# A change to a kernel

A Trainium2 kernel in Tile. Each change is traced through the code before it is run; then its result is given, and at the end why.

## The inputs

From the reference program:

~~~python
D_MODEL = 2048
BATCH = 1
SEQ = 256
DEPTH = 1
GRID_W = 64
HEAD_DIM = 128
NA_HEADS = 8
NA_WIDTH = NA_HEADS * HEAD_DIM
NA_WIN_ROWS = 8
NA_WIN_COLS = 16
DIFF_HEADS = 4
DIFF_QK_DIM = HEAD_DIM
DIFF_V_DIM = 2 * HEAD_DIM
DIFF_QK_WIDTH = DIFF_HEADS * 2 * DIFF_QK_DIM
DIFF_WIDTH = DIFF_HEADS * DIFF_V_DIM
MIX_WIDTH = NA_WIDTH + DIFF_WIDTH
IN_WIDTH = 3 * NA_WIDTH + 2 * DIFF_QK_WIDTH + DIFF_WIDTH
D_FF = -(-8 * D_MODEL // (3 * 256)) * 256
REL_BUCKETS = 32
REL_MAX_DIST = 128
Q_BLOCK = 128
LN_EPS = 1e-5
DEEPNORM_ALPHA = (2.0 * DEPTH) ** 0.25
DEEPNORM_BETA = (8.0 * DEPTH) ** -0.25
kernel_name = "hybrid_natten_diffattn_deepnorm_encoder"
_drawn_inputs = setup_inputs
def setup_inputs(seed: int = 0) -> dict:
    key = jax.random.key(seed)
    ks = jax.random.split(key, 20)
    f32 = jnp.float32
    beta = DEEPNORM_BETA
    col_scale = np.ones((IN_WIDTH,), dtype=np.float32)
    col_scale[2 * NA_WIDTH:3 * NA_WIDTH] = beta
    col_scale[IN_WIDTH - DIFF_WIDTH:] = beta
    w_in = jax.random.normal(ks[1], (DEPTH, D_MODEL, IN_WIDTH), f32) * (D_MODEL ** -0.5) * jnp.asarray(col_scale)
    return {
        'x': jax.random.normal(ks[0], (BATCH, SEQ, D_MODEL), f32),
        'ln_in_g': 1.0 + 0.02 * jax.random.normal(ks[2], (D_MODEL,), f32),
        'ln_in_b': 0.02 * jax.random.normal(ks[3], (D_MODEL,), f32),
        'w_in': w_in,
        'na_rpb': 0.1 * jax.random.normal(ks[4], (DEPTH, NA_HEADS, 2 * NA_WIN_ROWS - 1, 2 * NA_WIN_COLS - 1), f32),
        'lambda_q1': 0.1 * jax.random.normal(ks[5], (DEPTH, DIFF_QK_DIM), f32),
        'lambda_k1': 0.1 * jax.random.normal(ks[6], (DEPTH, DIFF_QK_DIM), f32),
        'lambda_q2': 0.1 * jax.random.normal(ks[7], (DEPTH, DIFF_QK_DIM), f32),
        'lambda_k2': 0.1 * jax.random.normal(ks[8], (DEPTH, DIFF_QK_DIM), f32),
        'diff_subln_g': 1.0 + 0.02 * jax.random.normal(ks[9], (DEPTH, DIFF_V_DIM), f32),
        'rel_bias_table': 0.1 * jax.random.normal(ks[10], (REL_BUCKETS, DIFF_HEADS), f32),
        'w_out': jax.random.normal(ks[11], (DEPTH, MIX_WIDTH, D_MODEL), f32) * (MIX_WIDTH ** -0.5) * beta,
        'ln1_g': 1.0 + 0.02 * jax.random.normal(ks[12], (DEPTH, D_MODEL), f32),
        'ln1_b': 0.02 * jax.random.normal(ks[13], (DEPTH, D_MODEL), f32),
        'w_gate': jax.random.normal(ks[14], (DEPTH, D_MODEL, D_FF), f32) * (D_MODEL ** -0.5) * beta,
        'w_up': jax.random.normal(ks[15], (DEPTH, D_MODEL, D_FF), f32) * (D_MODEL ** -0.5) * beta,
        'w_down': jax.random.normal(ks[16], (DEPTH, D_FF, D_MODEL), f32) * (D_FF ** -0.5) * beta,
        'ln2_g': 1.0 + 0.02 * jax.random.normal(ks[17], (DEPTH, D_MODEL), f32),
        'ln2_b': 0.02 * jax.random.normal(ks[18], (DEPTH, D_MODEL), f32),
    }
def setup_inputs(seed=0):
    import zlib
    import numpy as np
    out = dict(_drawn_inputs(seed))
    spreads = {}
    factors = {'na_rpb': 32.744,
     'lambda_k2': 7.165,
     'diff_subln_g': 22.679,
     'ln1_g': 7.96,
     'ln1_b': 7.7,
     'ln2_g': 7.858,
     'ln2_b': 8.027}
    for name, (base, spread) in spreads.items():
        noise = np.random.default_rng([zlib.crc32(name.encode()), seed]).standard_normal(out[name].shape)
        drawn = base * np.exp(spread * noise) if base else spread * noise
        out[name] = __import__('jax').numpy.asarray(drawn.astype(out[name].dtype))
    for name, factor in factors.items():
        out[name] = (out[name] * factor).astype(out[name].dtype)
    return out
~~~

## The kernel

This version passes the check below. Parts that the changes do not touch are left out, as marked.

~~~python
from contextlib import ExitStack
import numpy as np
import concourse.bass as bass
import concourse.tile as tile
from concourse import mybir
from concourse._compat import with_exitstack
F32 = mybir.dt.float32
F32R = mybir.dt.float32r
AF = mybir.ActivationFunctionType
ALU = mybir.AluOpType
AX = mybir.AxisListType
P = 128
S = 256
D = 2048
KT = D // P
DFF = 5632
NFC = DFF // 512
KF = DFF // P
# ... lines 19 to 21 left out
ALPHA = 2.0 ** 0.25
# ... lines 23 to 25 left out
MASKED = -1e30
ALL = slice(None)
SLACK = 1.6
BACKLOG = 3.0
SPARE = 2
URGENT = 3
# ... lines 32 to 37 stand in the diff
    def __getattr__(self, op):
        def call(*args, **kw):
            result = getattr(self.engine, op)(*args, **kw)
            outs, ins = [], []
            for i, (key, x) in enumerate([("", x) for x in args] + list(kw.items())):
                if hasattr(x, "tensor") and hasattr(x, "ap"):
                    (outs if key in ("out", "accum_out") or (i == 0 and not key) else ins).append(x)
# ... lines 45 to 49 left out
class Timed:
    LATENCY = dict(pe=0.2, act=0.15, dve=0.13, pool=0.1, dma=1.2)
# ... lines 52 to 66 left out
        at = np.array([ap.offset % dims[0][0] if dims[0][0] > 0 else 0])
# ... lines 68 to 72 left out
    def idle(self, *aps):
        return max([float(max(w.max(), r.max())) for w, r, _ in map(self.times, aps)], default=0.0)
    def note(self, name, op, outs, ins):
# ... lines 76 to 88 left out
        else:
            first = str(ins[0].dtype) if ins else ""
# ... lines 91 to 116 left out
class Banks:
    def __init__(self, nc, pool, nm):
        self.nc, self.pool, self.nm = nc, pool, nm
        self.count, self.left, self.passing = 0, [], []
    def settle(self):
        self.left += self.passing
        self.passing = []
    def take(self):
        self.settle()
        t = self.pool.tile([P, 512], F32, tag="acc", name=self.nm("acc"))
        if self.count < 8:
            self.count += 1
        else:
            old = min(self.left, key=lambda b: self.nc.idle(b))
            self.left.remove(old)
            self.nc.follows(t, old)
        return t
    def side(self):
        t = self.take()
        self.passing.append(t)
        return t
    def give(self, t):
        self.left.append(t)
# ... lines 140 to 146 stand in the diff
        self.tasks = []
    def add(self, gen, first=False):
        task = [None, gen]
        self.tasks.insert(0 if first else len(self.tasks), task)
    def advance(self, task):
        try:
            task[0] = next(task[1])
        except StopIteration:
            self.tasks.remove(task)
    def look(self):
        for task in list(self.tasks):
            if task[0] is None:
                self.advance(task)
    def at(self, task):
        engine, aps = task[0]
        when = self.nc.ready(*aps)
        return max(when, self.banks.next_idle()) if engine == "pe" else when
    def elementwise(self, now, backlog):
        for _ in range(4):
            self.look()
            done = False
            for task in list(self.tasks):
# ... lines 169 to 171 left out
                if clock < now + backlog and self.at(task) <= max(clock, now):
                    self.advance(task)
                    done = True
            if not done:
                return
    def best(self):
        self.look()
        stages = [(self.at(t), i) for i, t in enumerate(self.tasks) if t[0] is not None and t[0][0] == "pe"]
        if not stages:
            return None, 1e9
        now = self.nc.clock["pe"]
        for when, i in stages:
            if when + SLACK <= now:
                return self.tasks[i], when
        when, i = min(stages)
        return self.tasks[i], when
    def drain_until(self, cond):
        for _ in range(1000):
# ... lines 190 to 192 left out
            for task in list(self.tasks):
                if task[0] is not None:
                    self.advance(task)
                    break
        raise RuntimeError("side work does not end")
@with_exitstack
def layer_kernel(ctx: ExitStack, tc: tile.TileContext, A: dict, out: bass.AP):
# ... lines 200 to 202 left out
    small = ctx.enter_context(tc.tile_pool(name="small", bufs=4))
    tmp = ctx.enter_context(tc.tile_pool(name="tmp", bufs=2))
    slab = ctx.enter_context(tc.tile_pool(name="slab", bufs=SLOTS))
    dram = ctx.enter_context(tc.tile_pool(name="dram", bufs=1, space=bass.MemoryType.DRAM))
    ps = ctx.enter_context(tc.tile_pool(name="ps", bufs=8, space=bass.MemoryType.PSUM))
    uid = [0]
# ... lines 209 to 226 stand in the diff
        if uses[key] == n:
            leave(*tiles)
    rings = {}
    def ring(tag, bufs, shape=(P, 2, S), dt=F32):
        tiles = rings.setdefault(tag, [])
        tiles.append(tmp.tile(list(shape), dt, tag=tag, name=nm(tag), bufs=bufs))
        if len(tiles) > bufs:
            nc.follows(tiles[-1], tiles[-1 - bufs])
        return tiles[-1]
    banks = Banks(nc, ps, nm)
    bank, acc_bank = banks.side, banks.take
    h = [[slot([P, 1024]) for _ in range(2)] for _ in range(2)]
    def chunk(ts, c):
        return ts[c // 2][:, (c % 2) * 512 : (c % 2) * 512 + 512]
    def load_x(t):
        for c in range(4):
            nc.sync.dma_start(chunk(h[t], c), A["x"][0, t * P : (t + 1) * P, c * 512 : (c + 1) * 512])
    def bcast_vec(ap):
        ts = [slot([P, 1024]) for _ in range(2)]
        for i in range(2):
# ... lines 247 to 255 stand in the diff
    W_U = A["w_up"][0]
    W_D = A["w_down"][0]
    hT, mixT, h1T, mid = {}, {}, {}, {}
    for name, off in (("dq", 3072), ("dk", 4096), ("dv", 5120), ("nq", 0), ("nk", 1024), ("nv", 2048)):
        add_group(name, range(KT), [W_IN[:, off : off + 1024]], hT)
    for n in range(2):
        add_group(("o", n), list(range(8, 16)) + list(range(8)), [W_OUT[:, n * 1024 : (n + 1) * 1024]], mixT)
    def add_f(c):
        add_group(("f", c), range(KT), [W_G[:, c * 512 : (c + 1) * 512], W_U[:, c * 512 : (c + 1) * 512]], h1T)
# ... lines 265 to 275 stand in the diff
    mid_d = dram.tile([NFC * P, 1024], F32, name="mid_d")
# ... lines 277 to 292 stand in the diff
        w = 1024 // len(srcs)
        for i, src in enumerate(srcs):
            nc.sync.dma_start(r[:, i * w : (i + 1) * w], src[k * P : (k + 1) * P, :])
    def split_hi(u):
        wh[u] = slot([P, 1024], F32R)
        nc.scalar.activation(wh[u], raw[u], AF.Copy)
    def split_lo(u):
        wl[u] = slot([P, 1024], F32R)
        nc.vector.tensor_tensor(wl[u], raw[u], wh[u].bitcast(F32), op=ALU.subtract)
    acc = {}
    def tokens(x, t):
        return x[:, t] if len(x.shape) == 3 else x[:, t * P : (t + 1) * P]
    def mm_step(t, u):
        un = units[u]
# ... lines 307 to 309 left out
        xh, xl = un["lhs"][un["k"]]
        xh, xl = tokens(xh, t), tokens(xl, t)
        st, sp = un["first"], un["last"]
        hi, lo = wh[u], wl[u]
        nc.tensor.matmul(a0, xh, hi[:, :512], start=st, stop=False)
        nc.tensor.matmul(a1, xh, hi[:, 512:], start=st, stop=False)
        nc.tensor.matmul(a0, xh, lo[:, :512], start=False, stop=False)
        nc.tensor.matmul(a1, xh, lo[:, 512:], start=False, stop=False)
        nc.tensor.matmul(a0, xl, hi[:, :512], start=False, stop=sp)
        nc.tensor.matmul(a1, xl, hi[:, 512:], start=False, stop=sp)
        if t == 1:
            leave(hi, lo)
            g, k = un["group"], un["k"]
            if k % 4 == 3:
                if g == "nv":
# ... lines 325 to 332 stand in the diff
            acc[t] = [acc_bank() for _ in range(2)]
        for i, a in enumerate(acc[t]):
            nc.tensor.matmul(
                a, lhs[un["k"]], raw[u][:, i * 512 : (i + 1) * 512], start=un["first"], stop=un["last"]
            )
    FFN = 8 * KT
    SG = FFN + KT
    SE = SG + 2 * NSG * KT
# ... lines 341 to 343 left out
    L1 = 5
    L2 = 8
    R0 = 3
    R1 = 8
    AHEAD = 7
    AHEAD_S = 38
    AHEAD_N = 16
    NPRE = 7
    NPRE_S = 11
    stats, mv, rstd = {}, {}, {}
    def ln_chunk(key, c, src):
        if key not in stats:
            stats[key] = small.tile([P, 4, 6], F32, tag="stats", name=nm("stats"))
        nc.vector.bn_stats(stats[key][:, c, :], src)
    def rsqrt(dst, src, mul, post=None):
        nc.gpsimd.tensor_scalar(dst, src, mul, EPS, op0=ALU.mult, op1=ALU.add)
        w = dst.shape[1]
        nc.gpsimd.tensor_tensor(dst, dst, mhalf if w == 1 else mhalf.to_broadcast([P, w]), op=ALU.pow)
        if post is not None:
            nc.gpsimd.tensor_scalar(dst, dst, post, 0.0, op0=ALU.mult, op1=ALU.add)
# ... lines 364 to 372 left out
    def new_T(store, tiles, j):
        hi = slot([P, 4, S], F32R)
        lo = slot([P, 4, S], F32R)
        tiles[j] = (hi, lo)
# ... lines 377 to 383 left out
    side = Side(nc, banks)
    have = {}
    hT_tiles, h1T_tiles, mid_tiles, mixT_tiles = {}, {}, {}, {}
# ... lines 387 to 392 left out
    def ln_side(key, t, g, b, store, tiles, n_whole):
# ... lines 394 to 399 left out
        side.add(apply(), first=True)
        for c in range(4):
# ... lines 402 to 426 left out
            elif t == 0 and 4 * c < n_whole:
# ... lines 428 to 432 left out
                side.add(whole_split(key, c, f, tiles[c]))
            else:
                evac_T(bk, *tiles[c], t)
                have[key, t, c] = 1
    def whole_split(key, c, f, parts):
        return part_split(key, 0, c, f, parts, True)
    def part_split(key, t, c, f, parts, late):
        hi, lo = (x[:, :, t * P : (t + 1) * P] for x in parts)
        while late and (key, 1, 3) not in have:
            yield None
        yield "act", [f]
        nc.scalar.activation(hi, f, AF.Copy)
        yield "dve", [hi]
        nc.vector.tensor_tensor(lo, f, hi.bitcast(F32), op=ALU.subtract)
# ... lines 447 to 453 stand in the diff
            yield None
        yield "dve", [hF[c]]
        ab, cd = hF[c][:, k : k + 2, :P], hF[c][:, k : k + 2, P:]
        if i in SEVEN:
            n = 4
            f = ring("s", 4, (P, 4, P))
            nc.vector.tensor_tensor(f[:, 0], cd[:, 0], ab[:, 0], op=ALU.subtract)
            nc.vector.tensor_tensor(f[:, 3], cd[:, 0], cd[:, 1], op=ALU.subtract)
            nc.vector.tensor_tensor(f[:, 1], cd[:, 1], f[:, 0], op=ALU.subtract)
            nc.vector.tensor_tensor(f[:, 2], ab[:, 1], f[:, 1], op=ALU.subtract)
        else:
            n = 2
            f = ring("s", 4, (P, 4, P))
            nc.vector.tensor_tensor(f[:, :2], ab, cd, op=ALU.subtract)
        used(("hF", c), 4, hF[c])
# ... lines 469 to 476 stand in the diff
            halves.append(None)
        yield "act", [f]
        nc.scalar.activation(parts[:, 0], f, AF.Copy)
        yield "dve", [parts]
        nc.vector.tensor_tensor(parts[:, 1], f, parts[:, 0].bitcast(F32), op=ALU.subtract)
        forms[i] = [(parts[:, 0, m, :], parts[:, 1, m, :]) for m in range(n)]
        have["forms", i] = 1
# ... lines 484 to 589 left out
    def split_out(dst, src):
        hi, lo = dst
        nc.scalar.activation(hi, src, AF.Copy)
        nc.vector.tensor_tensor(lo, src, hi.bitcast(F32), op=ALU.subtract)
    def mm3(out, x, y, start=True, stop=True):
        (xh, xl), (yh, yl) = x, y
        nc.tensor.matmul(out, xh, yh, start=start, stop=False)
        nc.tensor.matmul(out, xh, yl, start=False, stop=False)
        nc.tensor.matmul(out, xl, yh, start=False, stop=stop)
    def cut(parts, *index):
        return tuple(x[index] for x in parts)
    def qk_side(name, t, nat):
        for n in range(2):
# ... lines 603 to 607 left out
            cols = slice(t * P, (t + 1) * P)
# ... lines 609 to 648 left out
    def diff_head(hd):
# ... lines 650 to 700 left out
        for half in range(2):
# ... lines 702 to 710 left out
        hi, lo = mixT_tiles[j]
        for half in range(2):
# ... lines 713 to 733 left out
    def na_head(hd):
# ... lines 735 to 770 left out
        for kt in range(2):
            mm3(
                bk[:, :S],
                cut(vt["nv", kt], ALL, slice(hd * P, (hd + 1) * P)),
# ... lines 775 to 778 left out
        for n in ("nq", "nk"):
            used((n, hd // 4), 4, *qk[n, hd // 4])
        used("nv", NA_H, *vt["nv", 0], *vt["nv", 1])
        j = hd // 4
        if j not in mixT_tiles:
            new_T(mixT, mixT_tiles, j)
        hi, lo = mixT_tiles[j]
# ... lines 786 to 792 stand in the diff
        f = ring("nb", 2, (P, 512))
        nc.scalar.copy(f, bk)
        nc.gpsimd.dma_start(mid_d[c * P : (c + 1) * P, t * 512 : (t + 1) * 512], f)
        have["mid whole", c] = have.get(("mid whole", c), 0) + 1
    def mid_hi(c):
        hi, lo = mid_tiles[c] = slot([P, 2, 4, P], F32R), slot([P, 2, 4, P], F32R)
        nc.scalar.activation(hi, mid_whole[c], AF.Copy)
# ... lines 800 to 806 stand in the diff
    sums = {}
    def op(engine, fn, reads=(), after=(), early=False):
        return dict(engine=engine, fn=fn, reads=reads, after=after, early=early, done=False)
    def one_parts(u):
        def lo():
            split_lo(u)
            leave(raw[u])
        return [op("act", lambda: split_hi(u), lambda: [raw[u]]), op("dve", lo, lambda: [wh[u]], (0,))]
    def seven_parts(u):
        r1, r2 = raw[u], raw[u + 1]
        s = sums[u] = {}
        def t1():
            s["t"] = slot([P, 2, 512])
            nc.vector.tensor_tensor(s["t"][:, 0], r1[:, :512], r1[:, 512:], op=ALU.add)
        def t3():
            nc.vector.tensor_tensor(s["t"][:, 1], r1[:, 512:], r2[:, 512:], op=ALU.add)
        def hi11():
            s["b11"] = slot([P, 2, 512], F32R)
            nc.scalar.activation(s["b11"][:, 0], r1[:, :512], AF.Copy)
        def lo11():
            nc.vector.tensor_tensor(s["b11"][:, 1], r1[:, :512], s["b11"][:, 0].bitcast(F32), op=ALU.subtract)
            leave(r1)
        def hi13():
            s["hi"], s["lo"] = slot([P, 2, 512], F32R), slot([P, 2, 512], F32R)
            nc.scalar.activation(s["hi"], s["t"], AF.Copy)
        def lo13():
            nc.vector.tensor_tensor(s["lo"], s["t"], s["hi"].bitcast(F32), op=ALU.subtract)
        def add(col):
            def to_t():
                nc.gpsimd.dma_start(s["t"][:, 0], r2[:, col * 512 : col * 512 + 512], accum_op=ALU.add)
            return to_t
        def hi(n):
            def f():
                s[n] = slot([P, 2, 512], F32R)
                nc.scalar.activation(s[n][:, 0], s["t"][:, 0], AF.Copy)
            return f
        def lo(n):
            def f():
                nc.vector.tensor_tensor(s[n][:, 1], s["t"][:, 0], s[n][:, 0].bitcast(F32), op=ALU.subtract)
                if n == 4:
                    leave(s["t"], r2)
            return f
        return [
            op("dve", t1, lambda: [r1], (), True),
            op("dve", t3, lambda: [r1, r2], (), True),
            op("act", hi13, lambda: [s["t"]], (0, 1), True),
            op("dve", lo13, lambda: [s["hi"]], (2,), True),
            op("pool", add(1), lambda: [s["lo"]], (3,), True),
            op("act", hi(2), lambda: [s["t"][:, 0]], (4,), True),
            op("dve", lo(2), lambda: [s[2][:, 0]], (5,), True),
            op("pool", add(0), lambda: [s[2][:, 1]], (6,), True),
            op("act", hi(4), lambda: [s["t"][:, 0]], (7,), True),
            op("dve", lo(4), lambda: [s[4][:, 0]], (8,), True),
            op("act", hi11, lambda: [r1]),
            op("dve", lo11, lambda: [s["b11"][:, 0]], (10,)),
            op("act", lambda: split_hi(u + 1), lambda: [r2]),
# ... lines 863 to 878 stand in the diff
            return lambda: (sums[u]["hi"][:, m], sums[u]["lo"][:, m])
# ... lines 880 to 886 stand in the diff
                (1, a_, b11),
                (2, b_, b(1, 0)),
                (3, f(2), b(1, 1)),
                (5, f(3), t13(0)),
# ... lines 891 to 896 stand in the diff
            (2, b_, b(1, 0)),
            (3, f(0), b(0, 1)),
            (3, f(1), b(1, 1)),
            (5, c_, b(0, 1)),
            (5, d_, b(1, 1)),
            (4, c_, b(0, 0)),
            (4, d_, b(1, 0)),
        ]
    q, part, gate = {}, {}, {}
# ... lines 906 to 925 stand in the diff
            nc.vector.tensor_tensor(e[:, 1], q[6], e[:, 0], op=ALU.subtract)
            vw = slot([P, 2, 512])
            nc.vector.tensor_tensor(vw[:, 0], q[7], e[:, 1], op=ALU.add)
            part["tiles"] = e, vw
            part["q1"], part["v"], part["vw"], part["w"] = e[:, 0], e[:, 1], vw[:, 0], vw[:, 1]
            for x in (1, 6, 7):
                banks.give(q.pop(x))
        if stop and m == 2:
            block_end(name, 0, 0, q[2], part["q1"], ALU.add)
            banks.give(q.pop(2))
        elif stop and m == 3:
            nc.vector.tensor_tensor(part["w"], q[3], part["v"], op=ALU.add)
            banks.give(q.pop(3))
        elif stop and m == 5:
            block_end(name, 0, 1, q[5], part["w"], ALU.add)
            block_end(name, 1, 1, q[5], part["vw"], ALU.add)
# ... lines 942 to 949 stand in the diff
            nc.vector.tensor_tensor(y, a, b, op=op)
            nc.scalar.activation(y, y, AF.Silu)
        else:
            y, m = ring("o", 2, (P, 512)), gate[t, half]
            nc.vector.tensor_tensor(y, a, b, op=op)
            nc.vector.tensor_tensor(m, m, y, op=ALU.mult)
            side.add(mid_side(2 * name[1] + half, t, m))
    ln1 = {}
    ln2 = {}
    def group_end(t, name):
        a = acc.pop(t)
# ... lines 961 to 963 left out
    def group_out(t, name, a):
# ... lines 965 to 976 left out
        elif name in ("dv", "nv"):
# ... lines 978 to 981 left out
        elif name[0] == "o":
            n = name[1]
            for i in range(2):
                y = chunk(h[t], 2 * n + i)
                nc.vector.scalar_tensor_tensor(y, y, ALPHA, a[i], op0=ALU.mult, op1=ALU.add)
                ln_chunk(("1", t), 2 * n + i, y)
            if n == 0 and t == 1:
                ln1["g"] = bcast_vec(A["ln1_g"])
                ln1["b"] = bcast_vec(A["ln1_b"])
            if n == 1:
                ln_end(("1", t))
                side.add(ln_side("1", t, ln1["g"], ln1["b"], h1T, h1T_tiles, NF1), first=True)
        elif name[0] == "f":
            c = name[1]
            m = ring("s", 4, (P, 512))
# ... lines 997 to 1015 stand in the diff
        key = ("2", 0)
        ln_end(key)
        for c in range(4):
            y = chunk(h[0], c)
            ln_scale(key, y, chunk(ln2["g"], c))
            ln_shift(key, y, chunk(ln2["b"], c))
            store(0, c)
            yield "dve", []
    def last_finish():
        key = ("2", 1)
        by_pe = [acc_bank() for _ in range(2)]
        for c, bk in enumerate(by_pe):
            nc.tensor.matmul(bk, ident, chunk(ln2["b"], c), start=True, stop=False)
        ln_end(key)
        rows = small.tile([P, P], F32, tag="rows", name="rows", bufs=1)
        nc.scalar.activation(rows, ident, AF.Copy, scale=rstd[key])
        for c, bk in enumerate(by_pe):
# ... lines 1033 to 1037 left out
            ln_shift(key, z, chunk(ln2["b"], 2 + c))
            store(1, 2 + c)
            store(1, c)
    def wanted(t, u, whole):
        g, k = units[u]["group"], units[u]["k"]
        if g[0] == "o":
            return "mix", k
        if g[0] == "d" and isinstance(g, tuple):
            return "mid", k // 4, t
        return "in" if u < FFN else "1", "whole" if whole else t, k // 4
    def possible(t, u, whole):
        return wanted(t, u, whole) in have
    def need(t, u, whole=False):
# ... lines 1051 to 1063 stand in the diff
                continue
            if u < FFN - 40:
# ... lines 1066 to 1111 stand in the diff
        o["done"] = True
    def next_part(coming, near, now):
        for p in coming:
            parts = prepare(*p)
            for o in parts:
                if o["done"] or not (o["early"] or p in near) or not all(parts[i]["done"] for i in o["after"]):
                    continue
                clock = nc.clock[o["engine"]]
                if clock <= now + SPARE and nc.ready(*o["reads"]()) <= max(clock, now):
                    return o
        return None
    class Step:
        def __init__(self, *what):
# ... lines 1125 to 1131 stand in the diff
                self.kind, self.top = "whole" if self.f else "tile", self.u
                self.parts = [] if self.f else [(self.u, False)]
        def load(self):
            nonlocal loaded
            until = self.top + (NPRE_S if self.kind == "product" else NPRE)
            while loaded <= until:
                load(loaded)
                loaded += 1
# ... lines 1140 to 1151 stand in the diff
            self.finish_parts()
            side.drain_until(self.possible)
            if self.kind == "product":
                _, x, w = products(self.u)[self.n]
                return [*x(), *w()]
            un = units[self.u]
            if self.f:
                return [raw[self.u], lhs_whole(self.u)[un["k"]]]
            t = self.t
            return [wh[self.u], wl[self.u], *(tokens(x, t) for x in un["lhs"][un["k"]])]
        def emit(self):
            if self.kind == "product":
                take_product(self.u, self.n)
                return
            if self.f:
                mm_step32(self.t, self.u, lhs_whole(self.u))
            else:
# ... lines 1169 to 1174 stand in the diff
        step.load()
        window = order[i : i + AHEAD_S]
        for s in window[:URGENT]:
            s.finish_parts()
        coming = list(dict.fromkeys(p for s in window for p in s.parts if p[0] in raw and (not p[1] or p[0] + 1 in raw)))
        near = {p for s in window[: AHEAD_N if step.kind == "product" else AHEAD] for p in s.parts}
        for _ in range(8):
            now = nc.clock["pe"]
            side.elementwise(now, BACKLOG)
            o = next_part(coming, near, now)
            while o is not None:
                emit_part(o)
# ... lines 1187 to 1193 stand in the diff
        step.emit()
    last_steps()
_INS = ['x', 'ln_in_g', 'ln_in_b', 'w_in', 'na_rpb', 'lambda_q1', 'lambda_k1', 'lambda_q2', 'lambda_k2',
        'diff_subln_g', 'rel_bias_table', 'w_out', 'ln1_g', 'ln1_b', 'w_gate', 'w_up', 'w_down', 'ln2_g', 'ln2_b']
def _constants():
    limits = [8, 12, 16, 23, 32, 46, 64, 91]
# ... lines 1200 to 1230 left out
~~~

## The check

Each version is built for the chip and then run in the instruction-level simulator with its race detector on. The run must end, and the outputs must be finite and agree with the reference within bounds. A version can fail by a data race, a semaphore race, a deadlock, NaN or inf, wrong values, a read of memory that it has not written, or a refusal by the build. The simulator fills memory that was never written with NaN and refuses most reads of bytes that still belong to an earlier tile. Tile gives a tile its slot at its first write; tiles of one tag take their slots in the order in which the code first writes them, while other ready work may be reordered; a deadlock over slots is found when the kernel is built.

## Change 1, to the kernel above

~~~diff
--- before.py
+++ after.py
@@ -32,6 +32,7 @@
 NSG = 5
 SLOTS = 46
 SEVEN = (0, 2, 4, 6)
+SEVEN_D = (range(0, 22, 2), range(0, 18, 2))
 class Engine:
     def __init__(self, timed, engine, name):
         self.timed, self.engine, self.name = timed, engine, name
@@ -140,7 +141,7 @@
     def next_idle(self):
         if self.count < 8:
             return 0.0
-        return min([self.nc.idle(b) for b in self.left + self.passing], default=0.0)
+        return min([self.nc.idle(b) for b in self.left + self.passing], default=1e9)
 class Side:
     def __init__(self, nc, banks):
         self.nc, self.banks = nc, banks
@@ -209,18 +210,21 @@
     def nm(s):
         uid[0] += 1
         return f"{s}_{uid[0]}"
-    slots = dict(used=0, left=[])
+    taken, left_over = [], []
     def slot(shape, dt=F32):
         t = slab.tile(shape, dt, tag="slab", name=nm("sl"))
-        if slots["used"] < SLOTS:
-            slots["used"] += 1
-        elif slots["left"]:
-            old = min(slots["left"], key=lambda x: nc.idle(x))
-            slots["left"].remove(old)
+        if len(taken) + len(left_over) >= SLOTS and left_over:
+            old = min(left_over, key=lambda x: nc.idle(x))
+            left_over.remove(old)
             nc.follows(t, old)
+        taken.append(t)
         return t
+    def room():
+        return SLOTS - len(taken)
     def leave(*tiles):
-        slots["left"] += tiles
+        for t in tiles:
+            taken.remove(t)
+            left_over.append(t)
     uses = {}
     def used(key, n, *tiles):
         uses[key] = uses.get(key, 0) + 1
@@ -247,9 +251,12 @@
             nc.gpsimd.dma_start(ts[i], ap[:, i * 1024 : (i + 1) * 1024].to_broadcast([P, 1024]))
         return ts
     units = []
-    def add_group(name, ks, srcs, lhs):
+    def add_group(name, ks, srcs, lhs, seven=None):
         for i, k in enumerate(ks):
-            units.append(dict(group=name, k=k, first=i == 0, last=i == len(ks) - 1, srcs=srcs, lhs=lhs))
+            un = dict(group=name, k=k, first=i == 0, last=i == len(ks) - 1, srcs=srcs, lhs=lhs)
+            un["pairs"] = seven is not None
+            un["seven"] = un["pairs"] and k // 2 in seven
+            units.append(un)
     W_IN = A["w_in"][0]
     W_OUT = A["w_out"][0]
     W_G = A["w_gate"][0]
@@ -265,11 +272,11 @@
     add_f(NFC - 1)
     for j in range(NSG):
         for name, w in (("g", W_G), ("u", W_U)):
-            add_group((name, j), range(KT), [w[:, j * 1024 : (j + 1) * 1024]], h1T)
+            add_group((name, j), range(KT), [w[:, j * 1024 : (j + 1) * 1024]], h1T, SEVEN)
     for c in range(2 * NSG, NFC - 1):
         add_f(c)
     for n in range(2):
-        add_group(("d", n), range(KF), [W_D[:, n * 1024 : (n + 1) * 1024]], mid)
+        add_group(("d", n), range(KF), [W_D[:, n * 1024 : (n + 1) * 1024]], mid, SEVEN_D[n])
     U = len(units)
     raw, wh, wl = {}, {}, {}
     h_d = dram.tile([2 * P, D], F32, name="h_d")
@@ -277,16 +284,26 @@
     def load(u):
         if u >= U:
             return
-        if u == U - KF - 10:
+        un = units[u]
+        if un["group"] == ("d", 0) and un["k"] == 24:
             for t in range(2):
                 h[t] = [slot([P, 1024]) for _ in range(2)]
                 for i in range(2):
                     nc.sync.dma_start(h[t][i], h_d[t * P : (t + 1) * P, i * 1024 : (i + 1) * 1024])
-        if units[u]["group"] == ("d", 0) and units[u]["k"] % 4 == 0:
-            c = units[u]["k"] // 4
+        if un["group"] == ("d", 0) and un["k"] % 4 == 0:
+            c = un["k"] // 4
             side.drain_until(lambda: have.get(("mid whole", c), 0) == 2)
             mid_whole[c] = slot([P, 2, 4, P])
             nc.sync.dma_start(mid_whole[c], mid_d[c * P : (c + 1) * P, :])
+        elif un["group"] == ("d", 1) and un["seven"] and un["k"] % 2 == 0:
+            i = un["k"] // 2
+            mid_pair[i] = slot([P, 2, 2, P])
+            nc.sync.dma_start(
+                mid_pair[i],
+                mid_d[i // 2 * P : (i // 2 + 1) * P, :].rearrange("p (a b) -> p a b", b=512)[
+                    :, :, i % 2 * 256 : (i % 2 + 1) * 256
+                ],
+            )
         r = slot([P, 1024])
         raw[u] = r
         k, srcs = units[u]["k"], units[u]["srcs"]
@@ -325,8 +342,6 @@
                     leave(*hT_tiles[k // 4])
                 elif g == ("o", 1):
                     leave(*mixT_tiles[k // 4])
-                elif g == ("d", 1):
-                    leave(*mid_tiles[k // 4])
     def mm_step32(t, u, lhs):
         un = units[u]
         if un["first"]:
@@ -447,7 +462,7 @@
         have[key, t, c] = 1
         if key == "1":
             used(("hF", c), 4, hF[c])
-    hF, forms, halves = {}, {}, []
+    hF, forms, halves, form_slots = {}, {}, [], []
     def more_forms(i):
         c, k = i // 2, 2 * (i % 2)
         while have.get(("hF", c), 0) < 2:
@@ -469,8 +484,10 @@
         f = f[:, :n]
         if n == 4:
             parts = slot([P, 2, n, P], F32R)
+            form_slots.append(parts)
         elif len(halves) % 2 == 0:
             halves.append(slot([P, 2, 2, 2, P], F32R))
+            form_slots.append(halves[-1])
             parts = halves[-1][:, 0]
         else:
             parts = halves[-1][:, 1]
@@ -786,7 +803,7 @@
         nc.scalar.activation(hi[:, hd % 4, :], bk[:, :S], AF.Copy)
         nc.vector.tensor_tensor(lo[:, hd % 4, :], bk[:, :S], hi[:, hd % 4, :].bitcast(F32), op=ALU.subtract)
         have["mix", hd] = 1
-    mid_whole = {}
+    mid_whole, mid_pair = {}, {}
     def mid_side(c, t, m):
         yield "pe", [m]
         bk = pe_transpose4(m)
@@ -800,7 +817,7 @@
     def mid_lo(c):
         hi, lo = mid_tiles[c]
         nc.vector.tensor_tensor(lo, mid_whole[c], hi.bitcast(F32), op=ALU.subtract)
-        leave(mid_whole[c])
+        used(("mid", c), 2 if any(i // 2 == c for i in SEVEN_D[0]) else 1, mid_whole[c])
         for i in range(4):
             mid[4 * c + i] = hi[:, :, i, :], lo[:, :, i, :]
         have["mid", c, 0] = have["mid", c, 1] = 1
@@ -863,16 +880,54 @@
             op("dve", lambda: split_lo(u + 1), lambda: [wh[u + 1]], (12,)),
         ]
     NEEDS = [(10, 11), (12, 13), (12, 13), range(4), range(4), range(7), range(10)]
+    form_tiles = {}
+    def add_mid_parts(u, parts):
+        i = units[u]["k"] // 2
+        c, first = i // 2, units[u]["group"][1] == 0
+        x = mid_whole[c][:, :, i % 2 * 2 : i % 2 * 2 + 2] if first else mid_pair[i]
+        n = len(parts)
+        if first and c not in mid_tiles:
+            parts += [
+                op("act", lambda: mid_hi(c), lambda: [x], (), True),
+                op("dve", lambda: mid_lo(c), lambda: [mid_tiles[c][0]], (n,), True),
+            ]
+            n += 2
+        def total():
+            f = parts[n]["f"] = slot([P, 4, P])
+            nc.vector.tensor_tensor(f[:, 0], x[:, 1, 0], x[:, 0, 0], op=ALU.subtract)
+            nc.vector.tensor_tensor(f[:, 3], x[:, 1, 0], x[:, 1, 1], op=ALU.subtract)
+            nc.vector.tensor_tensor(f[:, 1], x[:, 1, 1], f[:, 0], op=ALU.subtract)
+            nc.vector.tensor_tensor(f[:, 2], x[:, 0, 1], f[:, 1], op=ALU.subtract)
+            if first:
+                used(("mid", c), 2, mid_whole[c])
+            else:
+                leave(mid_pair[i])
+        def hi():
+            form_tiles[u] = slot([P, 2, 4, P], F32R)
+            nc.scalar.activation(form_tiles[u][:, 0], parts[n]["f"], AF.Copy)
+        def lo():
+            g = form_tiles[u]
+            nc.vector.tensor_tensor(g[:, 1], parts[n]["f"], g[:, 0].bitcast(F32), op=ALU.subtract)
+            leave(parts[n]["f"])
+            forms[u] = [(g[:, 0, m, :], g[:, 1, m, :]) for m in range(4)]
+            have["forms", u] = 1
+        parts += [
+            op("dve", total, lambda: [x], (), True),
+            op("act", hi, lambda: [parts[n]["f"]], (n,), True),
+            op("dve", lo, lambda: [form_tiles[u][:, 0]], (n + 1,), True),
+        ]
     def w_block(u, row, col):
         cols = slice(col * 512, col * 512 + 512)
         return wh[u + row][:, cols], wl[u + row][:, cols]
+    def is_down(u):
+        return units[u]["group"][0] == "d" and isinstance(units[u]["group"], tuple)
     def products(u):
         k = units[u]["k"]
         i = k // 2
         def x(row, t):
-            return lambda: tuple(p[:, t * P : (t + 1) * P] for p in h1T[k + row])
+            return lambda: tuple(tokens(p, t) for p in units[u]["lhs"][k + row])
         def f(m):
-            return lambda: forms[i][m]
+            return lambda: forms[u if is_down(u) else i][m]
         def b(row, col):
             return lambda: w_block(u, row, col)
         def t13(m):
@@ -880,7 +935,7 @@
         def t24(n):
             return lambda: (sums[u][n][:, 0], sums[u][n][:, 1])
         a_, b_, c_, d_ = x(0, 0), x(1, 0), x(0, 1), x(1, 1)
-        if i in SEVEN:
+        if units[u]["seven"]:
             def b11():
                 return sums[u]["b11"][:, 0], sums[u]["b11"][:, 1]
             return [
@@ -891,6 +946,17 @@
                 (7, f(0), t13(1)),
                 (6, f(1), t24(2)),
                 (4, d_, t24(4)),
+            ]
+        if is_down(u):
+            return [
+                (2, a_, b(0, 0)),
+                (2, b_, b(1, 0)),
+                (3, a_, b(0, 1)),
+                (3, b_, b(1, 1)),
+                (4, c_, b(0, 0)),
+                (4, d_, b(1, 0)),
+                (8, c_, b(0, 1)),
+                (8, d_, b(1, 1)),
             ]
         return [
             (2, a_, b(0, 0)),
@@ -906,20 +972,31 @@
     def take_product(u, n):
         m, x, w = products(u)[n]
         name = units[u]["group"]
-        start = m not in q
+        start, left, over = order_of[u, n]
         if start:
             q[m] = acc_bank()
-        left = [p[0] for v in range(u, SE, 2) if units[v]["group"] == name for p in products(v)[n + 1 if v == u else 0 :]]
         stop = m not in left
         (xh, xl), (yh, yl) = x(), w()
         nc.tensor.matmul(q[m], xh, yh, start=start, stop=False)
         nc.tensor.matmul(q[m], xh, yl, start=False, stop=False)
         nc.tensor.matmul(q[m], xl, yh, start=False, stop=stop)
-        if n + 1 == len(products(u)) and u == SE - 2:
-            leave(*[x for c in range(4) for x in h1T_tiles[c]])
-        if n + 1 == len(products(u)):
+        if over:
+            k = units[u]["k"]
             s = sums.get(u)
             leave(*([wh[u], wl[u]] if s is None else [s["b11"], s["hi"], s["lo"], s[2], s[4]]), wh[u + 1], wl[u + 1])
+            if u == SE - 2:
+                leave(*[x for c in range(4) for x in h1T_tiles[c]], *form_slots)
+            if is_down(u):
+                if u in form_tiles:
+                    leave(form_tiles[u])
+                if name[1] == 1 and k % 4 == 2:
+                    leave(*mid_tiles[k // 4])
+        if is_down(u):
+            down_ends(name[1], left, m)
+        else:
+            ffn_ends(name, left, m)
+    def ffn_ends(name, left, m):
+        stop = m not in left
         if not any(x in left for x in (1, 6, 7)) and 1 in q:
             e = slot([P, 2, 512])
             nc.scalar.copy(e[:, 0], q[1])
@@ -942,8 +1019,39 @@
             banks.give(q.pop(5))
         elif stop and m == 4:
             block_end(name, 1, 0, q[4], part["vw"], ALU.subtract)
-            leave(*part["tiles"])
             banks.give(q.pop(4))
+    def down_ends(n, left, m):
+        def y(t, half):
+            return chunk(h[t], 2 * n + half)
+        def into(t, half, a, op, last=False):
+            nc.vector.tensor_tensor(y(t, half), y(t, half), a, op=op)
+            if last:
+                ln_chunk(("2", t), 2 * n + half, y(t, half))
+        def scaled_into(t, half, a, op):
+            nc.vector.scalar_tensor_tensor(y(t, half), y(t, half), ALPHA, a, op0=ALU.mult, op1=op)
+        if not any(x in left for x in (1, 5, 6, 7)) and 1 in q:
+            e = slot([P, 2, 512])
+            nc.scalar.copy(e[:, 0], q[1])
+            nc.vector.tensor_tensor(e[:, 1], q[6], e[:, 0], op=ALU.subtract)
+            scaled_into(0, 0, q[1], ALU.add)
+            for t, half, op in ((0, 1, ALU.add), (1, 1, ALU.add), (1, 0, ALU.subtract)):
+                scaled_into(t, half, e[:, 1], op)
+            leave(e)
+            into(0, 1, q[5], ALU.add)
+            into(1, 1, q[5], ALU.add)
+            into(1, 1, q[7], ALU.add)
+            into(1, 0, q[7], ALU.subtract)
+            for x in (1, 5, 6, 7):
+                banks.give(q.pop(x))
+        if m not in left and m in (2, 3, 4, 8):
+            t, half = {2: (0, 0), 3: (0, 1), 4: (1, 0), 8: (1, 1)}[m]
+            into(t, half, q[m], ALU.add, True)
+            banks.give(q.pop(m))
+            if n == 0 and m == 2:
+                ln2["g"] = bcast_vec(A["ln2_g"])
+                ln2["b"] = bcast_vec(A["ln2_b"])
+            if n == 1 and m == 3:
+                side.add(finish())
     def block_end(name, t, half, a, b, op):
         if name[0] == "g":
             y = gate[t, half] = ring("s", 4, (P, 512))
@@ -997,19 +1105,6 @@
             nc.scalar.activation(m, a[0], AF.Silu)
             nc.vector.tensor_tensor(m, m, a[1], op=ALU.mult)
             side.add(mid_side(c, t, m))
-        else:
-            n = name[1]
-            if n == 0 and t == 0:
-                ln2["g"] = bcast_vec(A["ln2_g"])
-                ln2["b"] = bcast_vec(A["ln2_b"])
-            for i in range(2):
-                ffn_end(t, 2 * n + i, a[i])
-            if n == 1:
-                side.add(finish())
-    def ffn_end(t, c, a):
-        y = chunk(h[t], c)
-        nc.vector.scalar_tensor_tensor(y, y, ALPHA, a, op0=ALU.mult, op1=ALU.add)
-        ln_chunk(("2", t), c, y)
     def store(t, c):
         nc.sync.dma_start(out[0, t * P : (t + 1) * P, c * 512 : (c + 1) * 512], chunk(h[t], c))
     def finish():
@@ -1051,13 +1146,7 @@
         side.drain_until(lambda: possible(t, u, whole))
     def steps():
         t1 = 0
-        for u in range(U):
-            if SG <= u < SE:
-                if u % 2 == 0:
-                    for n in range(len(products(u))):
-                        yield u, n
-                t1 = u + 1
-                continue
+        for u in range(SG):
             f = u < NF0 or FFN <= u < FFN + NF1
             yield 0, u, f
             if f:
@@ -1066,46 +1155,29 @@
                 behind = max(1, NF0 - (u - NF0) // R0)
             elif u < FFN:
                 behind = max(1, L1 - (FFN - 1 - u) // 3) if u < FFN - 1 else 0
-            elif u < SG:
+            else:
                 behind = SG - 1 - u
-            elif u < U - 30:
-                behind = 1
-            else:
-                behind = max(1, L2 - (U - 1 - u) // 3) if u < U - 1 else 0
-            while t1 <= u - behind and t1 < U - L2:
+            while t1 <= u - behind:
                 yield 1, t1, False
                 t1 += 1
+        for u in range(SG, U, 2):
+            for n in range(4 if u >= U - L2 else len(products(u))):
+                yield u, n
     def last_steps():
-        us = range(U - L2, U)
-        for u in us:
-            Step(1, u, False).finish_parts()
-            need(1, u)
         side.drain_until(lambda: not side.tasks)
-        for i, a in enumerate(acc[1]):
-            cols = slice(i * 512, i * 512 + 512)
-            for u in us:
-                xh, xl = (tokens(x, 1) for x in mid[units[u]["k"]])
-                nc.tensor.matmul(a, xh, wh[u][:, cols], start=False, stop=False)
-                nc.tensor.matmul(a, xh, wl[u][:, cols], start=False, stop=False)
-                nc.tensor.matmul(a, xl, wh[u][:, cols], start=False, stop=u == U - 1)
-            ffn_end(1, 2 + i, a)
+        for half in range(2):
+            for u in range(U - L2, U, 2):
+                for n in range(4 + 2 * half, 6 + 2 * half):
+                    take_product(u, n)
         last_finish()
     def lhs_whole(u):
         return whole["in" if u < FFN else "1"]
     stages = {}
     def prepare(u, seven):
         if u not in stages:
-            if seven:
-                stages[u] = seven_parts(u)
-            else:
-                stages[u] = one_parts(u)
-                if units[u]["group"][0] == "d" and isinstance(units[u]["group"], tuple):
-                    c = units[u]["k"] // 4
-                    if units[u]["group"][1] == 0 and units[u]["k"] % 4 == 0:
-                        stages[u] += [
-                            op("act", lambda: mid_hi(c), lambda: [mid_whole[c]]),
-                            op("dve", lambda: mid_lo(c), lambda: [mid_tiles[c][0]], (2,)),
-                        ]
+            stages[u] = seven_parts(u) if seven else one_parts(u)
+            if seven and is_down(u):
+                add_mid_parts(u, stages[u])
         return stages[u]
     def emit_part(o):
         o["fn"]()
@@ -1125,7 +1197,7 @@
             if len(what) == 2:
                 self.u, self.n = what
                 self.kind, self.top = "product", self.u + 1
-                seven = units[self.u]["k"] // 2 in SEVEN
+                seven = units[self.u]["seven"]
                 self.parts = [(self.u, True)] if seven else [(self.u, False), (self.u + 1, False)]
             else:
                 self.t, self.u, self.f = what
@@ -1140,12 +1212,14 @@
         def possible(self):
             if self.kind == "product":
                 k = units[self.u]["k"]
+                if is_down(self.u):
+                    return ("mid", k // 4, 0) in have and (k > 2 or self.n < 6 or not side.tasks)
                 return ("forms", k // 2) in have and all(("1", t, k // 4) in have for t in range(2))
             return possible(self.t, self.u, self.f)
         def finish_parts(self):
             for p in self.parts:
                 ops = prepare(*p)
-                for o in [ops[i] for i in NEEDS[self.n]] if p[1] else ops:
+                for o in [ops[i] for i in NEEDS[self.n]] + ops[14:] if p[1] else ops:
                     if not o["done"]:
                         emit_part(o)
         def operands(self):
@@ -1169,6 +1243,19 @@
                 mm_step(self.t, self.u)
             if units[self.u]["last"]:
                 group_end(self.t, units[self.u]["group"])
+    order_of = {}
+    streams = {}
+    for u, n in [x for x in steps() if len(x) == 2] + [
+        (u, n) for half in range(2) for u in range(U - L2, U, 2) for n in range(4 + 2 * half, 6 + 2 * half)
+    ]:
+        streams.setdefault(units[u]["group"], []).append((u, n, products(u)[n][0]))
+    for stream in streams.values():
+        for i, (u, n, m) in enumerate(stream):
+            order_of[u, n] = (
+                m not in [x[2] for x in stream[:i]],
+                {x[2] for x in stream[i + 1 :]},
+                u not in [x[0] for x in stream[i + 1 :]],
+            )
     loaded = NPRE
     order = [Step(*what) for what in steps()]
     for i, step in enumerate(order):
@@ -1187,7 +1274,7 @@
                 o = next_part(coming, near, now)
             task, when = side.best()
             main = nc.ready(*step.operands()) if step.possible() else 1e9
-            if task is None or (when + SLACK > now and when + SLACK > main):
+            if task is None or when >= 1e8 or (when + SLACK > now and when + SLACK > main):
                 break
             side.advance(task)
         step.operands()
~~~

### Trace

1. The hunks in order.
   - `SEVEN_D` gives pair indices 0,2..20 for `("d",0)` and 0,2..16 for `("d",1)`.
   - `next_idle` now defaults to 1e9.
   - `slot`/`leave` keep the lists `taken` and `left_over`, and `room` is new.
   - `add_group` stores `pairs` and `seven`.
   - `load` reloads `h` at d0 k=24 and adds `mid_pair` DMAs.
   - `mm_step` loses its `("d",1)` leave.
   - `form_slots` collects the form tiles.
   - `mid_lo` counts uses of `mid_whole`, and `add_mid_parts` is new.
   - `products` gains an eight-product down branch.
   - `take_product` uses `order_of`, with `ffn_ends` and `down_ends` split out. `leave(*part["tiles"])` leaves its old place.
   - `steps`, `last_steps`, `prepare`, `possible` and `finish_parts` are rewritten.

2. Unit counts. KT=16, and `SG` = FFN+16 = 144, where FFN = 128 (six groups of 16, then two "o" groups). One f group precedes SG. SE = 144+160 = 304. Next, `range(2*NSG, NFC-1)` = range(10,10) is empty, so d0 is units 304..347 and d1 is 348..391, with U=392. Every unit from SG on is therefore in pairs, and `range(SG,U,2)` misses no f unit.

3. Does Strassen-Winograd on d come out right? The seven-form uses f0 = c−a, f3 = c−d, f1 = d−f0 = a+d−c and f2 = b−f1, taking ab as token half 0 and cd as half 1.
   - In `add_mid_parts`, x is `[P, 2(t), 2(k), P]`: f0 = x[1,0]−x[0,0], f3 = x[1,0]−x[1,1], f1 = x[1,1]−f0, f2 = x[0,1]−f1. The formulas agree.
   - The down outputs use q1 = a·b11, q6 = f1·t24(2), q7 = f0·t13(1), q5 = f3·t13(0), q2, q3 and q4.
   - The ffn form has v = q6−q1, w = q3+v, vw = q7+v, and outputs 00 = q2+q1, 01 = q5+w, 11 = q5+vw, 10 = vw−q4. The code's e[:,0] = q1 and e[:,1] = q6−q1 match this pattern.

4. Signs in the down ends. Output 00 gets α·y+q1, then q2. Output 01 gets v, q5, q3. Output 11 gets v, q5, q7. Output 10 gets α·y−v, then −q7, then `into(t, half, q[m], ALU.add, True)` with m=4.
   - The ffn form gives 10 = `tensor_tensor(y, q[4], vw, subtract)` = q4−vw, since the call passes a=q[4], b=part["vw"]. That is q4−v−q7, which agrees.
   - In ordinary pairs, product 4 carries c·b00+d·b10 with plus sign, so accumulating into q4 agrees.
   - The ordinary pairs put output 11 into m=8 rather than m=5. `stop and m==8` maps to (1,1), and in the ffn branch m=5 also goes into 01, which matches the f forms `f(0)`, `f(1)` in m=3. The down branch uses c·b01 and d·b11 directly into 8, and a·b01 and b·b11 into 3. Both are right.

5. Bank count. Down needs q keys 1 to 8, which is eight banks. Can `acc_bank` find one?
   - For d0, the first seven-pair opens 1,2,3,5,7,6,4 (seven), and 8 opens at the first ordinary pair, k=2. Eight are then held.
   - `take` with count 8 evaluates `min(self.left...)` after `settle`. `passing` holds side banks, whose evacuation need not yet have been issued.
   - Side work during d0 is limited by `next_idle`: with `left` and `passing` empty it returns 1e9, so `at` yields 1e9 and `best` returns it; the new `when >= 1e8` breaks the loop. A "pe" task is thus held off.
   - `mid_side` tasks must transpose before "mid whole" is 2. Those for c=9 come from group ("u",4), ending just before d0, and c=10 from the f group much earlier. The load of d0 k=36 calls `drain_until`, which can advance a pe task while all eight banks are held.

6. Is that reached? `possible` for a down step has `k > 2 or self.n < 6 or not side.tasks`. At k=0 n=6, or k=2 n≥6, it requires `not side.tasks`, and `operands` drains until that holds.
   - At k=0, n=6 is the seventh product, m=4: six banks are held before it, two free. At k=2, n=6 is the first m=8, with seven held and one free.
   - All mid_side tasks therefore drain before the eighth bank opens. Loads reach `top + NPRE_S` = u+12, so loads for k=36 come later with no side task left. The gate closes this for d0.

7. d1. d0's ends give banks 1,5,6,7 when the last seven-pair i=20 (k=40) has passed, and 2,3,4,8 in pair k=42. At d1 no side tasks exist apart from `finish`, which yields "dve" only. `side.add(finish())` is made at n==1, m==3.

8. Order at the tail of d1. With L2=8, units 384..391 are k=36..42, ordinary since SEVEN_D[1] ends at i=16 (k=32). The main steps yield n 0..3 only (m 2,3). Then `last_steps` does n=4,5 (m=4) for four pairs, then n=6,7 (m=8).
   - `order_of` is built from exactly this order, so `over` for u is at n=7, and `start`/`left` follow it.
   - m=2 ends at u=390 n=1, m=3 at u=390 n=3, which adds `finish`. `ln_end(("2",0))` needs chunks 0..3 of token 0: m=2 gives chunk 2 and m=3 chunk 3. Both stand.
   - `last_steps` first drains all tasks, so `finish` runs before the m=4 work. `last_finish` follows chunks (1,2) and (1,3), takes two banks, and banks 2,3,1,5,6,7 were given by then.

9. Who makes the operands for u=384..391 before `last_steps`? The main steps' `finish_parts` runs `one_parts` for both units of a pair on n=0, so wh/wl exist. `mid[k]` comes from `mid_hi`/`mid_lo` issued in d0.
   - `mid_tiles[c]` for every c needs `first and c not in mid_tiles` in a seven-pair of d0: i=0,2..20 covers c=i/2=0..10. All eleven are created.
   - Does the ordinary pair i odd of the same c find `mid`? It follows in order; `possible` needs `("mid",c,0) in have`, but `finish_parts` for p[1] emits `NEEDS + ops[14:]`. `seven_parts` is to be counted: t1,t3,hi13,lo13,add1,hi2,lo2,add0,hi4,lo4,hi11,lo11,hi,lo = 14, so `ops[14:]` is exactly the mid parts. This runs at n=0.

10. Late binding: `n = len(parts)` becomes 14, or 16 after the two. `mid_lo`'s after-tuple `(n,)` is evaluated as 14, the index of `mid_hi`. `parts[n]["f"]` in closures sees the final n, the `total` op. Before `total`, `hi`'s reads wait for `after`. It closes.

11. `used(("mid",c),2,...)`: `mid_lo` and `total` each count once, in either order. For `first`, each c has one seven pair, so it reaches 2. `leave` calls `taken.remove(t)`: tile equality may matter if `==` is elementwise, but no printed line defines it, and `left_over.remove`'s old form relied on the same operation.

12. Are double leaves possible, which would raise ValueError? b11, hi, lo, s[2], s[4] leave at `over`; t and r2 at lo(4); r1 at lo11. But r2 is read by `split_hi(u+1)` and `split_lo(u+1)`, indices 12 and 13. NEEDS lists (12,13) at n=1, before `range(10)` at n=6, yet `next_part` can emit lo(4) before 12. `follows` then links the new tile to the old at a moment when later reads of r2 are still to be written.   - The removed `leave(*part["tiles"])` strands e and vw for each of ten groups, 20 entries in `taken`. Those are Python list entries. Tile releases a tile after its traced accessors, so no real slot is lost by this alone.

13. Real slots then decide: 46 for the tag `slab`. `room()` is defined, but no changed line calls it, and neither `load` nor `next_part` checks for space. Live tiles at the start of d1 (u=348):
   - 11 `mid_tiles` pairs, held until d1 uses them: 22.
   - h: 4. ln2 g and b, made at d0's m==2 end: 4. Sum 30.
   - `until = top + NPRE_S` = 349+11 = 360, so raws 348..360: 13. Sum 43.
   - `mid_pair` for k=0,4,8,12: 4. Sum 47, before any split tile.

14. Do early splits lower the count? A seven-pair turns two raws and one mid_pair into b11, hi, lo, s2, s4, wh, wl and the form: eight tiles for three. Temporaries t and f come besides. Splitting raises the count, and `AHEAD_S` = 38 steps allows it for about five pairs ahead.

15. Can the waiting tile be served? Raw 360 waits for any release. `mid_tiles[0]` leaves only after d1 k=2, ln2 only in `finish`, h at the end, and pair 348's splits only after the products that read them. Those products need split tiles such as s[2], s[4] and the form. Any of these written after the blocked load must queue behind it, since first writes of one tag keep code order. If they were written earlier, their eight slots make an earlier load, or another pair's tiles, block instead. Few tiles can free before `over`, so a circular wait over slots is likely. The exact interleaving depends on left-out timing lines.

16. Remaining places: `mid_pair` reads mid_d ranges written for every c before d0's loads, ordered through Tile's DRAM tracking. New VectorE operations each read at most one PSUM operand, so `e[:,1]` = q6 − SBUF copy is legal. Each q bank's first matmul has start=True. Forecast: arithmetic and bank use hold, but slots run out around the d0/d1 boundary, which the build would report as a deadlock.

Verdict before the run: it deadlocks (chance of passing: 30 in 100).

### Result

The version deadlocked.

~~~text
DeadlockException: Deadlock detected!
Tile sl_1750_8453 (needed by I-8455, InstActivation from kernel.py::41) is waiting for a slot of tag 'slab' of pool 'slab' (bufs=46); all of that tag's slots are held by sl_1528_7478, sl_1529_7479, sl_1549_7575, sl_1550_7576, sl_1571_7679, sl_1572_7680, sl_1612_7830, sl_1613_7831, sl_1632_7918, sl_1633_7919, sl_1655_8021, sl_1656_8022, sl_1660_8058, sl_1661_8059, sl_1662_8062, sl_1663_8063, sl_1686_8164, sl_1687_8165, sl_1705_8253, sl_1706_8254, sl_1710_8268, sl_1712_8293, sl_1713_8295, sl_1721_8316, sl_1722_8317, sl_1723_8326, sl_1725_8351, sl_1726_8353, sl_1727_8355, sl_1731_8373, sl_1732_83 [cut]
If the tiles on a line above must be live at the same time, raise bufs= for their tag or give some of them another tag.
  line 1314, in kernel: with _tile.TileContext(nc) as tc:
~~~

## Trying a fix

Steps 13 to 15 found it: `sl_1750_8453`, an InstActivation tile, waits while others hold all 46 `slab` slots (list cut), because nothing consults `room()`. The repair needs a gate and honest counts: restore `leave(*part["tiles"])`, and leave `r1`, `r2` only after their last reads.

~~~diff
--- before.py
+++ after.py
@@ -30,4 +30,5 @@
 SPARE = 2
 URGENT = 3
+KEEP = 14
 NSG = 5
 SLOTS = 46
@@ -838,4 +839,5 @@
         def t3():
             nc.vector.tensor_tensor(s["t"][:, 1], r1[:, 512:], r2[:, 512:], op=ALU.add)
+            used(("raw", u), 2, r1)
         def hi11():
             s["b11"] = slot([P, 2, 512], F32R)
@@ -843,5 +845,8 @@
         def lo11():
             nc.vector.tensor_tensor(s["b11"][:, 1], r1[:, :512], s["b11"][:, 0].bitcast(F32), op=ALU.subtract)
-            leave(r1)
+            used(("raw", u), 2, r1)
+        def lo_next():
+            split_lo(u + 1)
+            used(("raw", u + 1), 2, r2)
         def hi13():
             s["hi"], s["lo"] = slot([P, 2, 512], F32R), slot([P, 2, 512], F32R)
@@ -862,5 +867,6 @@
                 nc.vector.tensor_tensor(s[n][:, 1], s["t"][:, 0], s[n][:, 0].bitcast(F32), op=ALU.subtract)
                 if n == 4:
-                    leave(s["t"], r2)
+                    leave(s["t"])
+                    used(("raw", u + 1), 2, r2)
             return f
         return [
@@ -878,5 +884,5 @@
             op("dve", lo11, lambda: [s["b11"][:, 0]], (10,)),
             op("act", lambda: split_hi(u + 1), lambda: [r2]),
-            op("dve", lambda: split_lo(u + 1), lambda: [wh[u + 1]], (12,)),
+            op("dve", lo_next, lambda: [wh[u + 1]], (12,)),
         ]
     NEEDS = [(10, 11), (12, 13), (12, 13), range(4), range(4), range(7), range(10)]
@@ -1020,4 +1026,5 @@
         elif stop and m == 4:
             block_end(name, 1, 0, q[4], part["vw"], ALU.subtract)
+            leave(*part["tiles"])
             banks.give(q.pop(4))
     def down_ends(n, left, m):
@@ -1185,4 +1192,6 @@
     def next_part(coming, near, now):
         for p in coming:
+            if p[0] >= SG and p[0] > coming[0][0] + 1 and room() <= KEEP:
+                continue
             parts = prepare(*p)
             for o in parts:
@@ -1207,5 +1216,5 @@
             nonlocal loaded
             until = self.top + (NPRE_S if self.kind == "product" else NPRE)
-            while loaded <= until:
+            while loaded <= until and (self.kind != "product" or loaded <= self.top + 2 or room() > KEEP):
                 load(loaded)
                 loaded += 1
~~~

Loads past the next pair and splits past the current pair now wait for more than 14 free slots. At the start of `("d", 1)` 30 tiles persist and two pairs in work need about 14 more, so 44 of 46 fit. Risks are the load at k=24, which takes six slots at once, tiles from left-out lines that `taken` miscounts, and a numerical or race fault that the deadlock hid. The margin makes a pass the likelier outcome. Chance of passing: 77 in 100.

The patched version passed the check.

The run confirms that gated lookahead with these slot counts builds and agrees in the simulator; the patched version was not run on a chip. It cures the fault and gives up some early loads and splits. No run tested the counting hunks or the margin of 14 alone. "splits past the current pair now wait" is too wide: `finish_parts` over `window[:URGENT]` still emits them ungated. The six-slot load at k=24 still tests for room only once. The "about 14" for two pairs in work is an estimate, and how far splits run ahead depends on timing lines left out here, so the pass does not show that the margin would hold for other counts.

## Why change 1 failed

The rule comes from the check: tiles of one tag get their slots in the order of their first writes, so a build deadlocks when all `bufs` slots are held by tiles whose remaining accesses cannot be ordered before the waiting first write, because they depend on it or on a first write of that tag after it. Before the change, down units were split singly, by ops that ran only when near, and the down steps loaded only to `top + NPRE`.

On a chip. The build stops while the instructions are being ordered, so no program exists and nothing reaches a chip.

The trace in hindsight. Steps 13 and 14 decided it: `room()` uncalled, demand of 47 against 46, eight tiles for three. False: step 3, "10 = vw−q4"; it is q4−vw, as step 4 then states. Step 8, "units 384..391 are k=36..42"; they are k=36..43.

Step 13's place, the start of d1, was a guess; the held tile names point rather to late d0, likely after the `h` reload at k=24. Step 15's cycle rested on left-out timing lines. Its "ln2 only in `finish`" is false: `last_finish` still reads `ln2["b"]`. Step 16's "written for every c before d0's loads" is too wide: the first d0 loads are issued during `("u", 4)`, before c=8 and c=9 are written, and `load` waits for each c by itself. The `mid_pair` loads of d1 still come after all of these writes.

The 20 stranded entries of step 12 took no real slot, but they would have misled any gate on `room()`. The early leave of `r2` in that step is likewise a slip of the count; it stood in the kernel that passed. The passing run settles in the simulator the arithmetic and the bank gate of steps 3 to 8.

To carry over. When a change lets tiles of one tag be prepared further ahead, add up the tiles that cannot leave until work that itself waits for a new tile of the tag, and compare with `bufs`; check that the helper counting free slots is actually called before loads and early ops, and that every tile is counted out at its last use.
